# A change to a kernel

A Trainium2 kernel in Tile. Each change is traced through the code before it is run; then its result is given, and at the end why.

## The inputs

From the reference program:

~~~python
D_MODEL = 1024
BATCH = 1
SEQ = 512
DEPTH = 2
GRID_W = 64
HEAD_DIM = 64
EPS = 1e-6
PLE_DIM = 256
NA_HEADS = 16
NA_WIDTH = NA_HEADS * HEAD_DIM
NA_WIN_ROWS = 8
NA_WIN_COLS = 16
NA_QCOLS = 16
NA_KCOLS = 32
DIL_PAIRS = ((128, 1), (512, 4), (2048, 16))
DIL_HEADS_PER_GROUP = 8
DIL_HEADS = DIL_HEADS_PER_GROUP * len(DIL_PAIRS)
DIL_WIDTH = DIL_HEADS * HEAD_DIM
DIL_OUT_WIDTH = DIL_HEADS_PER_GROUP * HEAD_DIM
ROPE_THETA = 500000.0
ROPE_DIM = HEAD_DIM // 4
SSM_INNER = 1536
SSM_HEAD_DIM = 64
SSM_HEADS = SSM_INNER // SSM_HEAD_DIM
SSM_GROUPS = 4
SSM_STATE = 128
SSM_CONV = 5
SSM_CHUNK = 128
SSM_CONV_DIM = SSM_INNER + 2 * SSM_GROUPS * SSM_STATE
IN_SPLITS = (NA_WIDTH, NA_WIDTH, NA_WIDTH, NA_WIDTH,
             DIL_WIDTH, DIL_WIDTH, DIL_WIDTH, DIL_OUT_WIDTH,
             SSM_CONV_DIM, SSM_INNER, 2 * SSM_HEADS,
             D_MODEL, D_MODEL, D_MODEL)
IN_WIDTH = sum(IN_SPLITS)
kernel_name = 'hybrid_natten_dilated_ssd_encoder'
~~~

The reference program's inputs, by name, type and shape:

~~~text
x: float32 [1, 512, 1024]
p: float32 [2, 1, 512, 256]
norm_w: float32 [2, 1024]
w_in: float32 [2, 1024, 16432]
na_rpb: float32 [2, 16, 15, 31]
conv_w: float32 [2, 5, 2560]
conv_b: float32 [2, 2560]
a_log: float32 [2, 2, 24]
dt_bias: float32 [2, 2, 24]
d_skip: float32 [2, 24]
ssm_norm_w: float32 [2, 1536]
w_oa: float32 [2, 1024, 1024]
w_ob: float32 [2, 512, 1024]
w_oc: float32 [2, 1536, 1024]
w_out: float32 [2, 1024, 1024]
ple_norm_w: float32 [2, 1024]
w_ple: float32 [2, 256, 1024]
w_ple_gate: float32 [2, 1024, 1024]
final_norm_w: float32 [1024]
~~~

## The kernel

This version passes the check below. Parts that the changes do not touch are left out, as marked.

~~~python
import heapq
from contextlib import ExitStack
import numpy as np
import concourse.bacc as bacc
import concourse.bass as bass
import concourse.tile as tile
from concourse import mybir
from concourse.bass_utils import run_bass_kernel_spmd
F32 = mybir.dt.float32
F32R = mybir.dt.float32r
AF = mybir.ActivationFunctionType
ALU = mybir.AluOpType
DEPTH = 2
S = 512
D = 1024
KT = D // 128
EPS = 1e-6
NEG = -1e30
QA, KA, VA, GA = 0, 1024, 2048, 3072
QB, KB, VB, GB = 4096, 5632, 7168, 8704
XBC, ZC, DTC = 9216, 11776, 13312
UA, UB, UC = 13360, 14384, 15408
V_NORM, V_PLE, V_SSM, V_CB, V_CW, V_DS, V_FIN, V_DTB, V_ALOG = 0, 8, 16, 28, 48, 148, 160, 168, 169
NV = 170
C_ID, C_ONE, C_EPS, C_MF, C_MB, C_RST = 0, 128, 256, 257, 385, 513
C_D1, C_D2, C_D0, C_ROTC, C_ROTS = 1025, 1153, 1281, 1537, 2049
NC_ = 2561
NBLK = 184
class Lazy:
    def __init__(self, base, ops=(), box=None, axes=None):
        self.base, self.ops, self.box, self.axes = base, ops, box, axes
    def _next(self, method, *args, **kw):
        return Lazy(self.base, self.ops + ((method, args, kw),), self.box)
    def __getitem__(self, idx):
        nxt = Lazy(self.base, self.ops + (("__getitem__", (idx,), {}),), self.box)
        if self.axes is None:
            return nxt
        tup = idx if isinstance(idx, tuple) else (idx,)
        box, axes = list(self.box), []
        for j, ax in enumerate(self.axes):
            if j >= len(tup):
                axes.append(ax)
                continue
            d, (o, n, st) = tup[j], box[ax]
            if isinstance(d, int):
                box[ax] = (o + d * st, 1, st)
            else:
                r = range(n)[d]
                lo, hi = (min(r[0], r[-1]), max(r[0], r[-1])) if len(r) else (0, 0)
                if abs(r.step) == 1 or st == 1:
                    box[ax] = (o + lo * st, hi - lo + 1, st)
                axes.append(ax)
        nxt.box = tuple(box)
        nxt.axes = axes if all(not isinstance(t, slice) or t.step in (None, 1) for t in tup) else None
        return nxt
    def rearrange(self, *a, **k):
        return self._next("rearrange", *a, **k)
    def bitcast(self, *a):
        nxt = self._next("bitcast", *a)
        nxt.axes = self.axes
        return nxt
    def unsqueeze(self, *a):
        return self._next("unsqueeze", *a)
    def to_broadcast(self, *a):
        return self._next("to_broadcast", *a)
    def partition_broadcast(self, *a):
        return self._next("partition_broadcast", *a)
    def real(self):
        ap = self.base.make()
        for m, a, k in self.ops:
            ap = getattr(ap, m)(*a, **k)
        return ap
class LazyTile(Lazy):
    def __init__(self, pool, shape, dtype, kw):
        self.pool, self.shape, self.dtype, self.kw = pool, list(shape), dtype, kw
        self.tile = None
        self.left = 0
        self.tag = (pool.name, kw["tag"]) if "tag" in kw else None
        super().__init__(self, (), tuple((0, n, 1) for n in shape), list(range(len(shape))))
    def make(self):
        if self.tile is None:
            self.tile = self.pool.pool.tile(self.shape, self.dtype, **self.kw)
        return self.tile
class LazyPool:
    def __init__(self, pool, name, space):
        self.pool, self.name, self.space = pool, name, space
        self.caps = {}
    def tile(self, shape, dtype, **kw):
        t = LazyTile(self, shape, dtype, kw)
        if t.tag:
            self.caps[t.tag] = kw["bufs"]
        return t
class Node:
    __slots__ = ("i", "eng", "method", "args", "kw", "tiles", "pred", "succ", "cost", "new", "dma", "table", "fetch", "issue",
                 "npred", "ready", "done", "rank")
LATENCY = {"PE": {"PE": 0.0, "*": 197.0}, "ACT": {"ACT": 63.0, "PE": 271.0, "POOL": 159.0, "*": 142.0},
           "DVE": {"DVE": 127.0, "PE": 287.0, "POOL": 155.0, "*": 128.0},
           "POOL": {"POOL": 102.0, "PE": 203.0, "*": 75.0}, "SP": {"*": 0.0}}
RELEASE = {"tensor": 197.0, "scalar": 271.0, "vector": 287.0, "gpsimd": 203.0}
QUEUE = {"sync": "SP", "scalar": "ACT", "gpsimd": "POOL", "vector": "DVE", "tensor": "PE"}
FLEX = {"either": ("vector", "gpsimd")}
def latency(a, b):
    if a.dma:
        return 160.0 if b.eng == "tensor" else 0.0
    row = LATENCY[QUEUE[a.eng]]
    return row.get(QUEUE.get(b.eng), row["*"])
def scattered(ap):
    if not isinstance(ap, Lazy):
        return False
    names = [m for m, a, k in ap.ops]
    return (ap.base.pool.space != bass.MemoryType.DRAM and ap.box[0][1] < 128) or "to_broadcast" in names or names == [
        "rearrange", "__getitem__"]
def cost(n, eng):
    args = list(n.args) + list(n.kw.values())
    lazy = [v for v in args if isinstance(v, Lazy)]
    out = n.kw.get("out", n.kw.get("out_", n.args[0] if n.args else None))
    if not isinstance(out, Lazy):
        out = lazy[0]
    free = 1
    for o, k, s in out.box[1:]:
        free *= k
    if n.dma:
        return 4.0 * free * out.box[0][1] / 360.0
    if eng == "tensor":
        if n.method == "transpose":
            return 107.0
        if lazy[1].base.dtype == F32R:
            return (0.418 * free + 13.5) * (0.6 if lazy[1].box[0][1] == 64 else 1.0)
        if out.box[0][1] <= 64:
            return 54.0 if out.box[0][0] >= 64 else 1.72 * max(free, 64)
        if lazy[1].box[0][1] == 64:
            return 240.0
        return 1.75 * max(free, 124)
    psum = any(v.base.pool.space == bass.MemoryType.PSUM for v in lazy)
    ptr = sum(1 for v in lazy if v.box[1:] and all(k == 1 for o, k, s in v.box[1:]))
    if eng == "scalar":
        return (51 if psum else 93) + 93 * ptr + free / 1.2
    if eng == "vector":
        if n.method == "reciprocal":
            return 64 + 6.27 * free
        if n.method == "tensor_tensor_reduce":
            ptr = 0
        half = n.method in ("tensor_copy", "tensor_scalar", "memset") and not psum
        return (64 + 61 * ptr + (free / 2 if half else free)) / 0.96
    if n.method == "memset":
        return 60 + free / 1.2
    if n.method == "tensor_copy":
        return 280 + free / 1.2
    if n.method == "tensor_mul" and any(v.box[-1][1] == 1 for v in lazy):
        return 1000.0
    return 160 + 2.08 * free
class Recorder:
    QUEUE = QUEUE
    def __init__(self, nc):
        self.real = nc
        self.nodes = []
        self.hist = {}
        self.pools = []
        self.floor = 0
    def __getattr__(self, name):
        if name not in self.QUEUE and name not in FLEX:
            raise AttributeError(name)
        return RecEngine(self, name)
    def pool(self, pool, name, space=None):
        p = LazyPool(pool, name, space)
        self.pools.append(p)
        return p
    @staticmethod
    def overlap(a, b):
        for (o, n, s), (p, m, t) in zip(a, b):
            if o + (n - 1) * s < p or p + (m - 1) * t < o:
                return False
        return True
    def add(self, eng, method, args, kw):
        n = Node()
        n.i, n.eng, n.method, n.args, n.kw = len(self.nodes), eng, method, args, kw
        n.dma = method == "dma_start"
        n.fetch = n.dma and isinstance(kw["out"], Lazy) and kw["out"].base.pool.space != bass.MemoryType.DRAM
        named = dict(kw)
        outs = [named[k] for k in ("out", "out_", "accum_out") if k in named]
        rest = [v for k, v in named.items() if k not in ("out", "out_", "accum_out")]
        pos = list(args)
        if "out" not in named and "out_" not in named:
            outs.append(pos.pop(0))
        rest += pos
        n.pred, n.succ, n.tiles = {}, [], {}
        for group, wr in ((rest, False), (outs, True)):
            for ap in group:
                if not isinstance(ap, Lazy):
                    continue
                t = ap.base
                n.tiles[t] = n.tiles.get(t, False) or wr
                whole = t.pool.space == bass.MemoryType.PSUM
                h = self.hist.setdefault(t, [])
                for (m, box, w) in h:
                    if (w or wr) and m is not n and (whole or self.overlap(box, ap.box)):
                        n.pred[m] = True
                if wr and (whole or all(o == 0 and k == sz for (o, k, s), sz in zip(ap.box, t.shape))):
                    h[:] = [x for x in h if x[0] is n]
                h.append((n, ap.box, wr))
        n.issue = 625.0 if n.dma and any(scattered(v) for v in (kw["out"], kw["in_"])) else 450.0
        n.table = None
        if method == "activation":
            f = args[2]
            n.table = "sqrt" if f == AF.Sqrt else "exp" if f in (AF.Exp, AF.Tanh) else None
        self.nodes.append(n)
    def emit(self, tc):
        order = self.schedule()
        with tc.manual_schedule():
            for n in order:
                f = lambda v: v.real() if isinstance(v, Lazy) else v
                getattr(getattr(self.real, n.eng), n.method)(*[f(a) for a in n.args],
                                                             **{k: f(v) for k, v in n.kw.items()})
    WINDOW = 2500
    AHEAD = 600
    def schedule(self):
        nodes = self.nodes
        free, used = {}, {}
        for p in self.pools:
            free.update(p.caps)
        first, last = {}, {}
        for n in nodes:
            for t in n.tiles:
                first.setdefault(t, n.i)
                last[t] = n.i
        self.caps = dict(free)
        self.live = {k: np.zeros(len(nodes) + 1, np.int32) for k in free}
        for t, i in first.items():
            if t.tag:
                self.live[t.tag][i:last[t] + 1] += 1
        over = {k: int(v.max()) for k, v in self.live.items() if v.max() > free[k]}
        assert not over, over
        seen = set()
        for n in nodes:
            n.new = []
            n.npred = len(n.pred)
            n.ready = 0.0
            for m in n.pred:
                m.succ.append(n)
            for t, wr in n.tiles.items():
                t.left += 1
                if t not in seen:
                    seen.add(t)
                    if t.tag:
                        n.new.append(t)
        avail = {q: [] for q in self.QUEUE}
        wait = {q: [] for q in self.QUEUE}
        for n in nodes:
            if n.npred == 0:
                for e in FLEX.get(n.eng, (n.eng,)):
                    heapq.heappush(avail[e], n.i)
        clock = dict.fromkeys(self.QUEUE, 0.0)
        busy = dict.fromkeys(self.QUEUE, 0.0)
        dge = dma = now = 0.0
        table, drain = None, False
        events, order = [], []
        front = 0
        scheduled = [False] * len(nodes)
        while len(order) < len(nodes):
            progress = False
            while scheduled[front]:
                front += 1
            for q in avail:
                if clock[q] > now:
                    continue
                w, av = wait[q], avail[q]
                while w and w[0][0] <= now:
                    heapq.heappush(av, heapq.heappop(w)[1])
                skipped, n = [], None
                while av:
                    i = av[0]
                    if i > front + self.WINDOW:
                        break
                    heapq.heappop(av)
                    if scheduled[i]:
                        continue
                    if not (nodes[i].dma and i > front + self.AHEAD) and self.fits(nodes[i], free, front):
                        n = nodes[i]
                        break
                    skipped.append(i)
                    if len(skipped) > 24:
                        break
                for i in skipped:
                    heapq.heappush(av, i)
                if n is None:
                    continue
                progress = True
                scheduled[n.i] = True
                order.append(n)
                n.eng = q
                n.cost = cost(n, q)
                for t in n.new:
                    free[t.tag] -= 1
                    self.live[t.tag][front:n.i] += 1
                if n.dma:
                    if q == "gpsimd":
                        begun = clock[q] = now + 1000.0
                    else:
                        begun = dge = max(dge, now) + n.issue
                        clock[q] = dge if q == "sync" else now + 400.0
                    dma = max(dma, begun + 650.0) + n.cost
                    n.done = dma + (910.0 if n.fetch else 1500.0)
                else:
                    c = n.cost
                    if n.table and n.table != table:
                        table = n.table
                        c += 1283.0
                    if q == "tensor":
                        half = n.cost in (54.0, 1.72 * 128)
                        c += 84.0 if drain and not half else 0.0
                        drain = half
                    clock[q] = n.done = now + c
                    busy[q] += c
                heapq.heappush(events, (n.done + (0.0 if n.dma else RELEASE[q]), n.i, 1))
                heapq.heappush(events, (clock[q], n.i, 0))
                for s in n.succ:
                    s.ready = max(s.ready, n.done + latency(n, s))
                    s.npred -= 1
                    if s.npred == 0:
                        for e in FLEX.get(s.eng, (s.eng,)):
                            heapq.heappush(wait[e], (s.ready, s.i))
                        heapq.heappush(events, (s.ready, s.i, 0))
                if front < len(nodes) and scheduled[front]:
                    break
            if progress:
                continue
            if not events:
                raise RuntimeError(f"no schedule at {front} {nodes[front].method} {free}")
            now = events[0][0]
            while events and events[0][0] <= now:
                _, i, kind = heapq.heappop(events)
                if kind:
                    for t in nodes[i].tiles:
                        t.left -= 1
                        if t.left == 0 and t.tag:
                            free[t.tag] += 1
                            self.live[t.tag][front:last[t] + 1] -= 1
        self.length, self.busy = now, busy
        return order
    def fits(self, n, free, front):
        if not n.new:
            return True
        need = {}
        for t in n.new:
            need[t.tag] = need.get(t.tag, 0) + 1
        for k, v in need.items():
            if free[k] < v or (front < n.i and self.live[k][front:n.i].max() + v > self.caps[k]):
                return False
        return True
class RecEngine:
    def __init__(self, rec, name):
        self.rec, self.name = rec, name
    def __getattr__(self, method):
        return lambda *a, **k: self.rec.add(self.name, method, a, k)
class Emit:
    def __init__(self, nc, tc, A, ctx):
        self.nc, self.tc, self.A = nc, tc, A
        self.plan = [[] for _ in range(DEPTH)]
        self.nblk = 0
        self.uid = 0
        spaces = {bass.MemoryType.PSUM: "PSUM", bass.MemoryType.DRAM: "DRAM"}
        P = lambda **k: nc.pool(ctx.enter_context(tc.tile_pool(**k)), k["name"], spaces.get(k.get("space")))
        self.cp = P(name="cp", bufs=1)
        self.wp = P(name="wp", bufs=2)
        self.hp = P(name="hp", bufs=8)
        self.tp = P(name="tp", bufs=1)
        self.pp = P(name="pp", bufs=1, space=bass.MemoryType.PSUM)
        self.dp = P(name="dp", bufs=2, space=bass.MemoryType.DRAM)
    def name(self, s):
        self.uid += 1
        return f"{s}_{self.uid}"
    NT = 55
    def t(self, shape=(128, 512), dtype=F32, nm="t"):
        return self.tp.tile(list(shape), dtype, tag="t", bufs=self.NT, name=self.name(nm))
    def small(self, shape, nm="sm", bufs=12):
        return self.tp.tile(list(shape), F32, tag="small", bufs=bufs, name=self.name(nm))
    def ps(self, tag, shape=(128, 512)):
        bufs = {"pj": 3, "sc": 2, "tr": 2, "av": 1}[tag]
        return self.pp.tile(list(shape), F32, tag=tag, bufs=bufs, name=self.name(tag))
    def fetch(self, raw, spec, ncols):
        idx = self.nblk
        self.nblk += 1
        self.plan[self.layer].append(spec)
        self.nc.sync.dma_start(out=raw[:, :ncols], in_=self.A["wt"][self.layer, idx][:, :ncols])
    def block(self, spec, ncols):
        nc = self.nc
        raw = self.wp.tile([128, 1024], F32, tag="raw", bufs=3, name=self.name("raw"))
        self.fetch(raw, spec, ncols)
        hi = self.wp.tile([128, 1024], F32R, tag="whi", bufs=3, name=self.name("whi"))
        lo = self.wp.tile([128, 1024], F32R, tag="wlo", bufs=3, name=self.name("wlo"))
        nc.scalar.copy(hi[:, :ncols], raw[:, :ncols])
        nc.vector.tensor_sub(lo[:, :ncols], raw[:, :ncols], hi.bitcast(F32)[:, :ncols])
        return hi, lo
    def mm3(self, ps, w, off, width, r, start, stop):
        nc = self.nc
        hi, lo = w
        rh, rl = r
        a, b = hi[:, off:off + width], lo[:, off:off + width]
        nc.tensor.matmul(ps, a, rh, start=start, stop=False)
        nc.tensor.matmul(ps, a, rl, start=False, stop=False)
        nc.tensor.matmul(ps, b, rh, start=False, stop=stop)
    def proj(self, arr, col, tokens=slice(0, S)):
        w = self.block([(arr, 128 * k, list(range(col, col + 128))) for k in range(KT)], KT * 128)
        ps = self.ps("pj", (128, tokens.stop - tokens.start))
        for k in range(KT):
            self.mm3(ps, w, 128 * k, 128, self.rhs(k, tokens), k == 0, k == KT - 1)
        return ps
    def rhs(self, k, tokens=slice(0, S)):
        return self.hh[k][:, tokens], self.hl[k][:, tokens]
    def vproj(self, arr, col, lhs):
        nc = self.nc
        w = [self.block([(arr, 128 * k, list(range(col, col + 256))) for k in range(4 * half, 4 * half + 4)], 1024)
             for half in range(2)]
        out = []
        for j in range(2):
            v = self.t((128, 2, 256), nm="v")
            pst = [self.ps("pj", (128, 256)) for _ in range(2)]
            for k in range(KT):
                hi, lo = w[k // 4]
                c = slice(256 * (k % 4), 256 * (k % 4) + 256)
                for i in range(2):
                    lh, ll = self.hh[k][:, lhs[2 * j + i]], self.hl[k][:, lhs[2 * j + i]]
                    nc.tensor.matmul(pst[i], lh, hi[:, c], start=k == 0, stop=False)
                    nc.tensor.matmul(pst[i], lh, lo[:, c], start=False, stop=False)
                    nc.tensor.matmul(pst[i], ll, hi[:, c], start=False, stop=k == KT - 1)
            for i in range(2):
                nc.scalar.copy(v[:, i], pst[i])
            out.append(v)
        return out
    def vproj_wide(self, cols):
        nc = self.nc
        pst = [self.ps(tag) for tag in ("pj", "pj", "tr", "av")]
        for b in range(4):
            hi, lo = self.block([("w_in", 128 * k, list(range(c, c + 256))) for k in (2 * b, 2 * b + 1) for c in cols],
                                1024)
            for t in range(4):
                for j in range(2):
                    k = 2 * b + j
                    w = slice(512 * j, 512 * j + 512)
                    lh, ll = self.hh[k][:, t:S:4], self.hl[k][:, t:S:4]
                    nc.tensor.matmul(pst[t], lh, hi[:, w], start=k == 0, stop=False)
                    nc.tensor.matmul(pst[t], ll, hi[:, w], start=False, stop=False)
                    nc.tensor.matmul(pst[t], lh, lo[:, w], start=False, stop=k == KT - 1)
        out = []
        for t in range(4):
            v = self.t((128, 2, 256), nm="v")
            nc.scalar.copy(v.rearrange("p g d -> p (g d)"), pst[t])
            out.append(v)
        return out
    def square_sum(self, parts, x, last=False, eng=None):
        nc = self.nc
        sq = self.t(nm="sq")
        nc.scalar.activation(sq, x, AF.Square)
        if parts and not last:
            nc.vector.tensor_add(parts[0], parts[0], sq)
        else:
            parts.append(sq)
    def rstd(self, parts, n, chunks=4):
        nc = self.nc
        col = self.ps("sc", (128, chunks))
# ... lines 461 to 467 left out
        r = self.ps("sc", (128, chunks, 128))
        for c in range(chunks):
            nc.tensor.matmul(r[:, c], std[:, c:c + 1].to_broadcast([128, 128]), self.ident, start=True, stop=True)
        return r.rearrange("p c l -> p (c l)")
    def split(self, hi, lo, src, scale=1.0):
        nc = self.nc
        if isinstance(scale, float) and scale == 1.0:
            nc.scalar.copy(hi, src)
            nc.vector.tensor_sub(lo, src, hi.bitcast(F32))
        else:
            nc.scalar.activation(hi, src, AF.Copy, scale=scale)
            nc.vector.scalar_tensor_tensor(lo, src, scale, hi.bitcast(F32), ALU.mult, ALU.subtract)
    def alloc_h(self, nm):
        return ([self.hp.tile([128, 576], F32R, tag="hh", bufs=8, name=self.name(nm + "h")) for _ in range(8)],
                [self.hp.tile([128, 576], F32R, tag="hl", bufs=8, name=self.name(nm + "l")) for _ in range(8)])
    def ypair(self):
        return self.t(dtype=F32R, nm="yh"), self.t(dtype=F32R, nm="yl")
    def vec(self, c, n=1, p=128):
        return self.vt[0:p, c:c + n]
    def silu2(self, ps):
        nc = self.nc
        zz = self.t(nm="zz")
        nc.scalar.copy(zz, ps)
        th = self.t(nm="th")
        nc.scalar.activation(th, ps, AF.Tanh, scale=0.5)
        nc.vector.scalar_tensor_tensor(zz, th, 1.0, zz, ALU.add, ALU.mult)
        return zz
    def constants(self):
        self.cst = [(a, b, self.cp.tile([128, b - a], F32, name=f"consts_{i}"))
                    for i, (a, b) in enumerate(((0, C_MF), (C_MF, C_D1), (C_D1, NC_)))]
        def c(o, n):
            return next(t[:, o - a:o - a + n] for a, b, t in self.cst if a <= o < b)
# ... lines 500 to 509 left out
    def load_constants(self, i):
        if self.layer == 0:
            a, b, t = self.cst[i]
            self.nc.sync.dma_start(out=t, in_=self.A["cst"][:, a:b])
    def load_x(self):
        self.x, self.ss = [], []
        for m in range(8):
            x = self.t(nm="x")
            self.nc.sync.dma_start(out=x, in_=self.A["xT"][128 * m:128 * m + 128, :])
            self.x.append(x)
        for m in range(8):
            self.square_sum(self.ss, self.x[m], m == 7, self.nc.vector)
    def embed_load(self):
        nc = self.nc
        pe = []
        for k in range(2):
            pr = self.t(nm="pr")
            nc.sync.dma_start(out=pr, in_=self.A["pT"][self.layer, 128 * k:128 * k + 128, :])
            ph = self.t(dtype=F32R, nm="ph")
            pl = self.t(dtype=F32R, nm="pl")
            self.split(ph, pl, pr)
            pe.append((ph, pl))
        self.pwd = self.dp.tile([8, 128, S], F32, tag="pwd", bufs=2, name=self.name("pwd"))
        blocks = [(m0, nm, self.block([("w_ple", 128 * k, list(range(128 * m, 128 * m + 128)))
                                       for m in range(m0, m0 + nm) for k in range(2)], 256 * nm))
                  for m0, nm in ((0, 2), (2, 2), (4, 4))]
        self.embed_steps = [(pe, w, m0, mm) for m0, nm, w in blocks for mm in range(nm)]
    def embed(self, steps):
        nc = self.nc
        for pe, w, m0, mm in steps:
            ps = self.ps("pj")
            for k in range(2):
                self.mm3(ps, w, 256 * mm + 128 * k, 128, pe[k], k == 0, k == 1)
            t = self.t(nm="pw")
            nc.scalar.copy(t, ps)
            self.late.append((self.pwd[m0 + mm], t))
    def norm_h(self):
        nc = self.nc
        r = self.rstd(self.ss, D)
        self.hh, self.hl = self.alloc_h("h")
        if self.layer:
            self.xd = self.dp.tile([8, 128, S], F32, tag="xd", bufs=1, name=self.name("xd"))
        else:
            self.xd = self.A["xT"].rearrange("(m p) s -> m p s", p=128)
        for k in range(8):
            h = self.t(nm="hn")
            nc.vector.scalar_tensor_tensor(h, self.x[k], self.vec(V_NORM + k), r, ALU.mult, ALU.mult)
            nc.scalar.copy(self.hh[k][:, 0:S], h)
            nc.vector.tensor_sub(self.hl[k][:, 0:S], h, self.hh[k][:, 0:S].bitcast(F32))
            nc.scalar.copy(self.hh[k][:, S:576], self.hh[k].bitcast(F32)[:, 0:64])
            nc.scalar.copy(self.hl[k][:, S:576], self.hl[k].bitcast(F32)[:, 0:64])
            if self.layer:
                self.late.append((self.xd[k], self.x[k]))
        self.x = None
    def dt_rows(self):
        nc = self.nc
        cols = ([DTC + i for i in range(24)] + [-1] * 8) * 1 + [DTC + 24 + i for i in range(24)] + [-1] * 8
        raw = self.wp.tile([128, 1024], F32, tag="raw", bufs=3, name=self.name("raw"))
        self.fetch(raw, [("w_in", 128 * k, cols) for k in range(KT)], 512)
        w = self.wp.tile([128, 1024], F32R, tag="whi", bufs=3, name=self.name("whi"))
        part = lambda t, i: t.rearrange("p (k i c) -> p k i c", i=2, c=64)[:, :, i]
        rv = raw[:, 0:512].rearrange("p (k c) -> p k c", c=64)
        nc.scalar.copy(part(w, 0), rv)
        nc.vector.tensor_sub(part(w, 1), rv, part(w.bitcast(F32), 0))
        ps = self.ps("pj")
        for k in range(KT):
            for i, r in enumerate(self.rhs(k)):
                nc.tensor.matmul(ps, w[:, 128 * k:128 * k + 128], r, start=k == 0 and i == 0, stop=k == KT - 1 and i == 1)
        R = (64, S)
        xr = self.t(R, nm="dx")
# ... lines 580 to 584 left out
        w = self.t(R, nm="dw")
        nc.vector.tensor_scalar(w, u, 2.0, None, ALU.add)
        nc.vector.reciprocal(w, w)
        nc.vector.tensor_mul(w, w, u)
# ... lines 589 to 592 left out
        for k in range(7, 0, -1):
            nc.vector.scalar_tensor_tensor(q, q, 1.0 / (2 * k + 1), w2, ALU.add, ALU.mult)
        nc.vector.scalar_tensor_tensor(q, q, 1.0, w, ALU.add, ALU.mult)
        dt = self.t(R, nm="dt")
        nc.vector.tensor_scalar(xr, xr, 0.0, None, ALU.max)
        nc.vector.scalar_tensor_tensor(dt, q, 2.0, xr, ALU.mult, ALU.add)
        na = self.small((64, 1), "na")
        nc.scalar.activation(na, self.vec(V_ALOG, 1, 64), AF.Exp)
# ... lines 601 to 604 left out
        nc.vector.tensor_tensor_scan(out=ac[0:32], data0=self.rst[0:32], data1=a[0:32], initial=0.0,
                                     op0=ALU.mult, op1=ALU.add)
        nc.vector.tensor_tensor_scan(out=ac[32:64, ::-1], data0=self.rst[32:64, ::-1], data1=a[32:64, ::-1],
                                     initial=0.0, op0=ALU.mult, op1=ALU.add)
        cf = self.t(R, nm="cf")
        acv = ac.rearrange("p (c l) -> p c l", c=4)
        cfv = cf.rearrange("p (c l) -> p c l", c=4)
        for lo, e in ((0, 127), (32, 0)):
            nc.vector.tensor_sub(cfv[lo:lo + 32], acv[lo:lo + 32, :, e:e + 1].to_broadcast([32, 4, 128]),
                                 acv[lo:lo + 32])
        nc.scalar.activation(cf, cf, AF.Exp)
        nc.vector.tensor_mul(cf, cf, dt)
        eac = self.t(R, nm="eac")
        nc.scalar.activation(eac, ac, AF.Exp)
        el = self.small((64, 4), "el")
        for lo, e in ((0, 127), (32, 0)):
            nc.scalar.activation(el[lo:lo + 32].unsqueeze(2), acv[lo:lo + 32, :, e:e + 1], AF.Exp)
        self.acd = self.dp.tile([64, S], F32, tag="acd", bufs=2, name=self.name("acd"))
        self.ead = self.dp.tile([64, S], F32, tag="ead", bufs=2, name=self.name("ead"))
        eld = self.dp.tile([64, 4], F32, tag="eld", bufs=2, name=self.name("eld"))
# ... lines 625 to 627 left out
        self.dec = self.tp.tile([128, 64, 4], F32, tag="dec", bufs=1, name=self.name("dec"))
# ... lines 629 to 631 left out
        for nm, src in (("acT", ac), ("dtT", dt), ("cfT", cf)):
# ... lines 633 to 635 left out
            o = self.tp.tile([128, 4, 64], F32, tag=nm, bufs=1, name=self.name(nm))
# ... lines 637 to 639 left out
    def conv(self, i):
        nc = self.nc
        pj = self.proj("w_in", XBC + 128 * i)
        W = lambda k: self.cwh[:, 20 + 5 * i + k:20 + 5 * i + k + 1]
# ... lines 644 to 656 left out
    def transpose4(self, src):
        nc = self.nc
        tr = self.ps("tr", (128, 4, 128))
        for c in range(4):
            nc.tensor.transpose(tr[:, c], src[:, 128 * c:128 * c + 128], self.ident)
        o = self.t((128, 4, 128), nm="tT")
        nc.scalar.copy(o, tr)
        return o
    def ssm_group(self, g):
        nc = self.nc
        B = self.conv(12 + g)
        C = self.conv(16 + g)
        cb = self.ps("sc", (128, 4, 128))
# ... lines 670 to 679 left out
    def ssm_pair(self, p, C, cbf, cbb, Bt):
# ... lines 681 to 685 left out
        for d in range(2):
# ... lines 687 to 691 left out
            st = self.ps("sc", (128, 3, 128))
# ... lines 693 to 695 left out
            E = self.t((128, 3, 128), nm="ent")
# ... lines 697 to 724 left out
        yd = self.ps("av", (128, 4, 128))
# ... lines 726 to 737 left out
            yo = self.ps("sc", (128, 3, 128))
# ... lines 739 to 747 left out
        self.yc.append((yh, yl))
    def out_c(self, half):
        nc = self.nc
        for m in range(8):
# ... lines 752 to 761 left out
    def gate_c(self):
        nc = self.nc
        r = self.t(nm="rc")
        nc.scalar.copy(r, self.rstd(self.ssc, 1536))
        for m in range(8):
            ps = self.proj("w_in", UC + 128 * m)
            th = self.t(nm="uth")
            nc.scalar.activation(th, ps, AF.Tanh, scale=0.5)
            nc.vector.scalar_tensor_tensor(th, th, 1.0, r, ALU.add, ALU.mult)
            nc.vector.tensor_mul(self.acc[m], self.acc[m], th)
    def rotary(self, ps, apart):
        nc = self.nc
        q = self.t((128, 4, 128) if apart else (128, S), nm="rq")
        sh = self.t((128, 4, 128) if apart else (128, S), nm="rs")
        view = (lambda t: t.rearrange("p (m t) -> p t m", t=4)) if apart else (lambda t: t)
        nc.scalar.copy(q, view(ps))
        flat = (lambda t: t.rearrange("p t m -> p (t m)")) if apart else (lambda t: t)
        nc.vector.stream_shuffle(out=flat(sh), in_=flat(q), mask=self.shuf)
        nc.vector.tensor_mul(q, q, view(self.rotc))
        nc.vector.tensor_mul(sh, sh, view(self.rots))
        nc.vector.tensor_add(q, q, sh)
        return q
    def dil_half(self, hf):
        nc = self.nc
        st = self.tp.tile([128, 2, 4, 100], F32, tag="st", bufs=1, name=self.name("st"))
# ... lines 787 to 790 left out
        O = {}
        Z = {}
        for pp in range(2):
            P = 2 * hf + pp
# ... lines 795 to 800 left out
                av = self.ps("av", (128, 4, 128))
# ... lines 802 to 830 left out
        M = self.t((4, S), nm="M")
# ... lines 832 to 840 left out
        fd = self.dp.tile([3, 4, S], F32, tag="fd", bufs=2, name=self.name("fd"))
# ... lines 842 to 844 left out
        for pp in range(2):
# ... lines 846 to 856 left out
    STATS = [[(0, 32 * g) for g in range(3)], [(0, 96), (1, 0), (1, 32)]]
    def stats(self, st, g, hl):
        (a, x), (b, y) = self.STATS[0][g], self.STATS[1][g]
        return (lambda t: st[:, a, t, x + hl:x + hl + 1]), (lambda t: st[:, b, t, y + hl:y + hl + 1])
    def scores(self, pair, q, k, kl):
        nc = self.nc
        sc = [self.ps("sc", (128, 2, 256)) for _ in range(2)]
        for h in range(2):
            for ii in range(2):
                nc.tensor.matmul(sc[h][:, ii], q(h, pair, ii), k(h, pair, ii), start=ii == 0, stop=False)
        for ii in range(2):
            for h in range(2):
                own = slice(64 * h, 64 * h + 64)
                nc.tensor.matmul(sc[h][:, ii], q(h, pair, ii)[own], kl(pair, ii, own), start=False, stop=ii == 1)
        return sc
    def turn(self, p):
        nc = self.nc
        tr = self.ps("tr", (128, 4, 128))
        pv = p.rearrange("p a (c k) -> p (a c) k", k=128) if p.shape[1] == 2 else p
        for c in range(4):
            nc.tensor.transpose(tr[:, c], pv[:, c], self.ident)
        pt = self.t((128, 4, 128), nm="pt")
        nc.scalar.copy(pt, tr)
        return pt
    def dil_near(self, q, k, kl, st, hl):
        nc = self.nc
        base = (0, 64, 192, 256)
# ... lines 884 to 913 left out
        return pts
    def dil_pair(self, g, q, k, st, hl):
        nc = self.nc
        sc = [self.ps("sc", (128, 4, 128)) for _ in range(2)]
# ... lines 918 to 934 left out
    def gate_add(self, m, col, arr, ys, block=None):
        nc = self.nc
        th = self.t(nm="uth")
        nc.scalar.activation(th, self.proj("w_in", col + 128 * m), AF.Tanh, scale=0.5)
        w, off = block()
        ps = self.ps("pj")
        for k in range(len(ys)):
            self.mm3(ps, w, off + 128 * k, 128, ys[k], k == 0, k == len(ys) - 1)
        nc.vector.scalar_tensor_tensor(th, th, 1.0, ps, ALU.add, ALU.mult)
        nc.vector.tensor_add(self.acc[m], self.acc[m], th)
    def merge_b(self):
        for m2 in range(4):
            hold = {}
            def blk(m):
                if m % 2 == 0:
                    hold["w"] = self.block([("w_ob", 128 * k, list(range(128 * mm, 128 * mm + 128)))
                                            for mm in (m, m + 1) for k in range(4)], 1024)
                return hold["w"], 512 * (m % 2)
            for m in (2 * m2, 2 * m2 + 1):
                self.gate_add(m, UB, "w_ob", self.yb, lambda: blk(m))
    def na_unit(self, u):
        nc = self.nc
        vn = self.vproj("w_in", VA + 256 * u, [slice(128 * t, 128 * t + 128) for t in range(4)])
        vd = self.dp.tile([S, 256], F32, tag="vd", bufs=2, name=self.name("vd"))
# ... lines 959 to 961 left out
        V = {}
# ... lines 963 to 967 left out
        for pp in range(2):
            P = 2 * u + pp
# ... lines 970 to 974 left out
            av = self.ps("av", (128, 4, 128))
# ... lines 976 to 987 left out
            self.ya.append((yh, yl))
    def stack(self, qp, kp, scale=1.0, perm=lambda t: t, view=lambda t: t, eng=None):
        nc = self.nc
        eng = eng or nc.vector
# ... lines 992 to 1012 left out
    BAND = (0, 8, 24, 32)
    def na_pair(self, q, k, kl, P):
# ... lines 1015 to 1019 left out
        for h in range(2):
            bt = self.tp.tile([128, 3, 256], F32, tag="nb", bufs=2, name=self.name("nb"))
# ... lines 1022 to 1049 left out
    def merge_a(self):
        for m in range(8):
            self.gate_add(m, UA, "w_oa", self.ya, lambda: (self.block(
                [("w_oa", 128 * k, list(range(128 * m, 128 * m + 128))) for k in range(8)], 1024), 0))
    def tail(self):
        nc = self.nc
        mh, ml = self.alloc_h("m")
        for m in range(8):
            self.split(mh[m][:, 0:S], ml[m][:, 0:S], self.acc[m], 0.5)
        self.hh, self.hl = mh, ml
        self.x, self.ss = [], []
        g2 = []
        for m in range(8):
# ... lines 1063 to 1068 left out
            yh, yl = self.ypair()
            self.split(yh, yl, x, self.vec(V_PLE + m))
            self.x.append(x)
            g2.append((yh, yl))
        r = self.t(nm="r2")
        nc.scalar.copy(r, self.rstd(self.ss, D))
        self.hh, self.hl = [g[0] for g in g2], [g[1] for g in g2]
        last = self.layer == DEPTH - 1
        for c in [slice(0, 256), slice(256, 512)] if last else [slice(0, 512)]:
            self.ss = []
            for m in range(8):
                self.ple_gate(m, c, r, not last)
            if last:
                self.final(c)
    def ple_gate(self, m, c, r, halve):
# ... lines 1084 to 1089 left out
        sq = self.t((128, n), nm="sq")
        for o in ((0, n // 2), (n // 2, n)) if halve and m == 7 else ((0, n),):
            o = slice(*o)
            x = self.x[m][:, c.start + o.start:c.start + o.stop]
            nc.vector.tensor_mul(th[:, o], ps[:, o], r[:, c.start + o.start:c.start + o.stop])
            nc.scalar.activation(th[:, o], th[:, o], AF.Tanh, scale=0.5)
            nc.vector.scalar_tensor_tensor(th[:, o], th[:, o], 1.0, pw[:, o], ALU.add, ALU.mult)
            nc.vector.scalar_tensor_tensor(x, th[:, o], 0.5, x, ALU.mult, ALU.add)
            nc.scalar.activation(sq[:, o], x, AF.Square)
        if self.ss and m < 7:
            nc.vector.tensor_add(self.ss[0], self.ss[0], sq)
        else:
            self.ss.append(sq)
    def final(self, c):
        nc = self.nc
        n = c.stop - c.start
        r = self.rstd(self.ss, D, n // 128)
        for m in range(0, 8, 2):
            o = self.t((128, 2, n), nm="out")
            for i in range(2):
                nc.vector.scalar_tensor_tensor(o[:, i], self.x[m + i][:, c], self.vec(V_FIN + m + i), r,
                                               ALU.mult, ALU.mult)
            nc.sync.dma_start(out=self.A["outT"][128 * m:128 * m + 256, c].rearrange("(i p) s -> p i s", p=128), in_=o)
    def stores(self):
        for dst, src in self.late:
            self.nc.gpsimd.dma_start(out=dst, in_=src)
        self.load_constants(2)
    ORDER = ("N0 L S0 N1 S1 N2 S2 O0 S3 O1 G D0 N3 D1 A B",
             "N0 L S0 N1 S1 N2 S2 O0 S3 O1 G D0 N3 D1 A B")
    def run(self):
        nc = self.nc
        self.shuf = list(range(8, 16)) + list(range(0, 8)) + list(range(16, 32))
        self.layer = 0
        self.constants()
        for layer in range(DEPTH):
            self.layer = layer
            self.nblk = 0
            self.vt = self.tp.tile([128, NV], F32, tag="vt", bufs=2, name=self.name("vt"))
            self.late = []
            self.embed_load()
            if layer == 0:
                self.load_x()
            self.load_constants(0)
            nc.sync.dma_start(out=self.vt, in_=self.A["vec"][layer])
            self.cwh = self.tp.tile([128, 120], F32, tag="cwh", bufs=1, name=self.name("cwh"))
            nc.vector.tensor_scalar(self.cwh, self.vec(V_CB, 120), 0.5, None, ALU.mult)
            self.norm_h()
            self.embed(self.embed_steps)
            self.load_constants(1)
            self.ssc, self.yc, self.acc, self.yb, self.ya = [], [], [], [], []
            self.dt_rows()
            step = {"S": self.ssm_group, "O": self.out_c, "D": self.dil_half, "N": self.na_unit,
                    "L": self.stores, "G": self.gate_c, "B": self.merge_b, "A": self.merge_a}
            for s in self.ORDER[layer].split():
                step[s[0]](*[int(c) for c in s[1:]])
            self.tail()
def constants():
# ... lines 1147 to 1155 left out
    c[:, C_D2:C_D2 + 128] = np.where(i[None] % 4 == i[:, None] % 4, 0.0, NEG)
    inv = np.float32(500000.0) ** (-np.arange(0, 16, 2, dtype=np.float32) / np.float32(16))
    ang = np.arange(S, dtype=np.float32)[:, None] * inv.astype(np.float32)[None, :]
    cos, sin = np.cos(ang).T, np.sin(ang).T
    for o in (0, 64):
# ... lines 1161 to 1216 left out
def build():
    nc = bacc.Bacc("TRN2", target_bir_lowering=False, num_devices=1)
    A = {}
    for n, shape in (("xT", (D, S)), ("pT", (DEPTH, 256, S)), ("wt", (DEPTH, NBLK, 128, 1024)),
                     ("vec", (DEPTH, 128, NV)), ("nab", (DEPTH, 16, 128, 3, 256)), ("cst", (128, NC_))):
        A[n] = nc.dram_tensor(n, shape, F32, kind="ExternalInput").ap()
    A["outT"] = nc.dram_tensor("outT", (D, S), F32, kind="ExternalOutput").ap()
    with tile.TileContext(nc) as tc, ExitStack() as ctx:
        rec = Recorder(nc)
        e = Emit(rec, tc, A, ctx)
        e.run()
        rec.emit(tc)
    nc.finalize()
    return nc, e.plan
def prepare(a, plan):
    return {
        "xT": np.ascontiguousarray(a["x"][0].T),
        "pT": np.ascontiguousarray(a["p"][:, 0].transpose(0, 2, 1)),
        "wt": pack(a, plan),
        "vec": vectors(a),
        "nab": na_bias(a["na_rpb"]),
        "cst": constants(),
    }
def kernel(**inputs):
    a = {k: np.asarray(v) for k, v in inputs.items()}
    nc, plan = build()
    assert max(len(p) for p in plan) == NBLK, [len(p) for p in plan]
    arrays = prepare(a, plan)
    r = run_bass_kernel_spmd(nc, [arrays], core_ids=[0])
    return np.ascontiguousarray(r.results[0]["outT"].T)[None]
~~~

## The check

Each version is built for the chip and then run in the instruction-level simulator with its race detector on. The run must end, and the outputs must be finite and agree with the reference within bounds. A version can fail by a data race, a semaphore race, a deadlock, NaN or inf, wrong values, a read of memory that it has not written, or a refusal by the build. The simulator fills memory that was never written with NaN and refuses most reads of bytes that still belong to an earlier tile. Tile gives a tile its slot at its first write; tiles of one tag take their slots in the order in which the code first writes them, while other ready work may be reordered; a deadlock over slots is found when the kernel is built.

## Change 1, to the kernel above

~~~diff
--- before.py
+++ after.py
@@ -91,8 +91,8 @@
             self.caps[t.tag] = kw["bufs"]
         return t
 class Node:
-    __slots__ = ("i", "eng", "method", "args", "kw", "tiles", "pred", "succ", "cost", "new", "dma", "table", "fetch", "issue",
-                 "npred", "ready", "done", "rank")
+    __slots__ = ("i", "eng", "method", "args", "kw", "tiles", "pred", "succ", "cost", "dma", "table", "fetch", "issue",
+                 "npred", "ready", "done", "rank", "split", "drain", "mode")
 LATENCY = {"PE": {"PE": 0.0, "*": 197.0}, "ACT": {"ACT": 63.0, "PE": 271.0, "POOL": 159.0, "*": 142.0},
            "DVE": {"DVE": 127.0, "PE": 287.0, "POOL": 155.0, "*": 128.0},
            "POOL": {"POOL": 102.0, "PE": 203.0, "*": 75.0}, "SP": {"*": 0.0}}
@@ -125,11 +125,11 @@
         if n.method == "transpose":
             return 107.0
         if lazy[1].base.dtype == F32R:
-            return (0.418 * free + 13.5) * (0.6 if lazy[1].box[0][1] == 64 else 1.0)
+            return 111.0 if lazy[1].box[0][1] == 64 else 0.418 * free + 13.5
         if out.box[0][1] <= 64:
             return 54.0 if out.box[0][0] >= 64 else 1.72 * max(free, 64)
         if lazy[1].box[0][1] == 64:
-            return 240.0
+            return 136.0
         return 1.75 * max(free, 124)
     psum = any(v.base.pool.space == bass.MemoryType.PSUM for v in lazy)
     ptr = sum(1 for v in lazy if v.box[1:] and all(k == 1 for o, k, s in v.box[1:]))
@@ -175,6 +175,9 @@
         n = Node()
         n.i, n.eng, n.method, n.args, n.kw = len(self.nodes), eng, method, args, kw
         n.dma = method == "dma_start"
+        n.split = False
+        n.drain = eng != "tensor" and any(isinstance(v, Lazy) and v.base.pool.space == bass.MemoryType.PSUM
+                                          for v in list(args) + list(kw.values()))
         n.fetch = n.dma and isinstance(kw["out"], Lazy) and kw["out"].base.pool.space != bass.MemoryType.DRAM
         named = dict(kw)
         outs = [named[k] for k in ("out", "out_", "accum_out") if k in named]
@@ -198,12 +201,18 @@
                 if wr and (whole or all(o == 0 and k == sz for (o, k, s), sz in zip(ap.box, t.shape))):
                     h[:] = [x for x in h if x[0] is n]
                 h.append((n, ap.box, wr))
+        n.mode = None
+        if eng == "tensor":
+            w = args[1]
+            n.mode = ("half" if w.box[0][1] == 64 else "pair" if args[0].box[0][1] == 64 else
+                      "wide" if w.base.dtype == F32R else "full")
         n.issue = 625.0 if n.dma and any(scattered(v) for v in (kw["out"], kw["in_"])) else 450.0
         n.table = None
         if method == "activation":
             f = args[2]
             n.table = "sqrt" if f == AF.Sqrt else "exp" if f in (AF.Exp, AF.Tanh) else None
         self.nodes.append(n)
+        return n
     def emit(self, tc):
         order = self.schedule()
         with tc.manual_schedule():
@@ -211,6 +220,8 @@
                 f = lambda v: v.real() if isinstance(v, Lazy) else v
                 getattr(getattr(self.real, n.eng), n.method)(*[f(a) for a in n.args],
                                                              **{k: f(v) for k, v in n.kw.items()})
+    EARLY = 300
+    DRAIN = 60
     WINDOW = 2500
     AHEAD = 600
     def schedule(self):
@@ -230,29 +241,25 @@
                 self.live[t.tag][i:last[t] + 1] += 1
         over = {k: int(v.max()) for k, v in self.live.items() if v.max() > free[k]}
         assert not over, over
-        seen = set()
+        self.first, self.placed = first, set()
         for n in nodes:
-            n.new = []
             n.npred = len(n.pred)
+            n.rank = n.i - (self.EARLY if n.split else self.DRAIN if n.drain else 0)
             n.ready = 0.0
             for m in n.pred:
                 m.succ.append(n)
             for t, wr in n.tiles.items():
                 t.left += 1
-                if t not in seen:
-                    seen.add(t)
-                    if t.tag:
-                        n.new.append(t)
         avail = {q: [] for q in self.QUEUE}
         wait = {q: [] for q in self.QUEUE}
         for n in nodes:
             if n.npred == 0:
                 for e in FLEX.get(n.eng, (n.eng,)):
-                    heapq.heappush(avail[e], n.i)
+                    heapq.heappush(avail[e], (n.rank, n.i))
         clock = dict.fromkeys(self.QUEUE, 0.0)
         busy = dict.fromkeys(self.QUEUE, 0.0)
         dge = dma = now = 0.0
-        table, drain = None, False
+        table, mode = None, None
         events, order = [], []
         front = 0
         scheduled = [False] * len(nodes)
@@ -265,11 +272,12 @@
                     continue
                 w, av = wait[q], avail[q]
                 while w and w[0][0] <= now:
-                    heapq.heappush(av, heapq.heappop(w)[1])
+                    i = heapq.heappop(w)[1]
+                    heapq.heappush(av, (nodes[i].rank, i))
                 skipped, n = [], None
                 while av:
-                    i = av[0]
-                    if i > front + self.WINDOW:
+                    r, i = av[0]
+                    if r > front + self.WINDOW:
                         break
                     heapq.heappop(av)
                     if scheduled[i]:
@@ -281,7 +289,7 @@
                     if len(skipped) > 24:
                         break
                 for i in skipped:
-                    heapq.heappush(av, i)
+                    heapq.heappush(av, (nodes[i].rank, i))
                 if n is None:
                     continue
                 progress = True
@@ -289,9 +297,10 @@
                 order.append(n)
                 n.eng = q
                 n.cost = cost(n, q)
-                for t in n.new:
+                for t in self.new(n):
+                    self.placed.add(t)
                     free[t.tag] -= 1
-                    self.live[t.tag][front:n.i] += 1
+                    self.live[t.tag][front:first[t]] += 1
                 if n.dma:
                     if q == "gpsimd":
                         begun = clock[q] = now + 1000.0
@@ -306,9 +315,8 @@
                         table = n.table
                         c += 1283.0
                     if q == "tensor":
-                        half = n.cost in (54.0, 1.72 * 128)
-                        c += 84.0 if drain and not half else 0.0
-                        drain = half
+                        c += 0.0 if n.mode == mode else 45.0 if {n.mode, mode} == {"wide", "full"} else 95.0
+                        mode = n.mode
                     clock[q] = n.done = now + c
                     busy[q] += c
                 heapq.heappush(events, (n.done + (0.0 if n.dma else RELEASE[q]), n.i, 1))
@@ -338,15 +346,16 @@
         self.length, self.busy = now, busy
         return order
     def fits(self, n, free, front):
-        if not n.new:
-            return True
-        need = {}
-        for t in n.new:
+        need, until = {}, {}
+        for t in self.new(n):
             need[t.tag] = need.get(t.tag, 0) + 1
+            until[t.tag] = max(until.get(t.tag, 0), self.first[t])
         for k, v in need.items():
-            if free[k] < v or (front < n.i and self.live[k][front:n.i].max() + v > self.caps[k]):
+            if free[k] < v or (front < until[k] and self.live[k][front:until[k]].max() + v > self.caps[k]):
                 return False
         return True
+    def new(self, n):
+        return [t for t in n.tiles if t.tag and t not in self.placed]
 class RecEngine:
     def __init__(self, rec, name):
         self.rec, self.name = rec, name
@@ -388,8 +397,9 @@
         self.fetch(raw, spec, ncols)
         hi = self.wp.tile([128, 1024], F32R, tag="whi", bufs=3, name=self.name("whi"))
         lo = self.wp.tile([128, 1024], F32R, tag="wlo", bufs=3, name=self.name("wlo"))
-        nc.scalar.copy(hi[:, :ncols], raw[:, :ncols])
-        nc.vector.tensor_sub(lo[:, :ncols], raw[:, :ncols], hi.bitcast(F32)[:, :ncols])
+        for n in (nc.scalar.copy(hi[:, :ncols], raw[:, :ncols]),
+                  nc.vector.tensor_sub(lo[:, :ncols], raw[:, :ncols], hi.bitcast(F32)[:, :ncols])):
+            n.split = True
         return hi, lo
     def mm3(self, ps, w, off, width, r, start, stop):
         nc = self.nc
@@ -556,8 +566,6 @@
             nc.vector.scalar_tensor_tensor(h, self.x[k], self.vec(V_NORM + k), r, ALU.mult, ALU.mult)
             nc.scalar.copy(self.hh[k][:, 0:S], h)
             nc.vector.tensor_sub(self.hl[k][:, 0:S], h, self.hh[k][:, 0:S].bitcast(F32))
-            nc.scalar.copy(self.hh[k][:, S:576], self.hh[k].bitcast(F32)[:, 0:64])
-            nc.scalar.copy(self.hl[k][:, S:576], self.hl[k].bitcast(F32)[:, 0:64])
             if self.layer:
                 self.late.append((self.xd[k], self.x[k]))
         self.x = None
@@ -1111,11 +1119,14 @@
                                                ALU.mult, ALU.mult)
             nc.sync.dma_start(out=self.A["outT"][128 * m:128 * m + 256, c].rearrange("(i p) s -> p i s", p=128), in_=o)
     def stores(self):
+        nc = self.nc
+        for h in self.hh + self.hl:
+            nc.scalar.copy(h[:, S:576], h.bitcast(F32)[:, 0:64])
         for dst, src in self.late:
             self.nc.gpsimd.dma_start(out=dst, in_=src)
         self.load_constants(2)
-    ORDER = ("N0 L S0 N1 S1 N2 S2 O0 S3 O1 G D0 N3 D1 A B",
-             "N0 L S0 N1 S1 N2 S2 O0 S3 O1 G D0 N3 D1 A B")
+    ORDER = ("N0 L S0 N1 S1 N2 S2 O0 S3 N3 O1 G D0 D1 A B",
+             "N0 L S0 N1 S1 N2 S2 O0 S3 N3 O1 G D0 D1 A B")
     def run(self):
         nc = self.nc
         self.shuf = list(range(8, 16)) + list(range(0, 8)) + list(range(16, 32))
~~~

### Trace

1. The hunks, in order.
 - `Node.__slots__`: drops `new`, adds `split`, `drain`, `mode`.
 - `cost`: two matmul estimates change, to 111.0 and 136.0.
 - `add`: sets `split`, `drain`, `mode`, and returns the node.
 - `schedule`: ready heaps hold `(rank, i)`; rank is `i-300` for split nodes and `i-60` for non-tensor nodes that touch PSUM. `n.new` becomes `self.new(n)`, from `first` and `placed`. The PE switch charge goes by `mode`.
 - `fits`: takes its range up to `until`, the largest `first[t]`.
 - `block`: marks its copy and subtraction as split (tags `raw`, `whi`, `wlo`, 3 slots each).
 - `norm_h`/`stores`: 16 copies into columns 512:576 of `hh`/`hl` move to step L.
 - `ORDER`: N3 moves ahead of O1, G and D0 (tag `t`, 55 slots; the weight plan).

2. Names. `RecEngine.__getattr__` returns `lambda *a, **k: self.rec.add(...)`, and `add` now ends `return n`, so `n.split = True` lands on a Node with that slot. Both uses of `n.new`, in the placing loop and in `fits`, are replaced. `self.new` is a real method of Recorder, so `__getattr__` is not reached. `first` and `placed` are set before the first call to `fits`. `n.mode` reads `args[0]` and `args[1]`; every printed tensor call passes them by position, for example `nc.tensor.matmul(ps, a, rh, start=start, stop=False)` and `nc.tensor.transpose(tr[:, c], src[...], self.ident)`. A `to_broadcast` weight is still a Lazy with `base` and `box`. No name fault appears.

3. Costs. They feed only the simulated clock and thus the emission order. Dependences come from `n.pred`, and a successor enters a heap only at `npred == 0`. A wrong estimate cannot break an order. Closed.

4. Can rank emit a consumer before its producer? A split copy at i=1000 gets rank 700, yet it enters `wait` only after its fetch DMA is scheduled, and it is popped when `ready` has passed. The subtraction reads `hi`, so the copy is its predecessor. Emission therefore stays a topological order of recorded dependences, and Tile builds semaphores from that emission. PSUM boxes count as `whole`, so writes to a bank keep program order against all its other accesses, accumulation groups included.

5. Can slots be over-given? Take two writers of disjoint columns of one tile, at i=500 (first) and i=510. Suppose 510 is ready first. `new(510)` now includes the tile, `free` drops by one, and `live[front:500]` rises. When 500 comes, the tile is in `placed`, so there is no second charge. An unplaced tile means its first user is unscheduled, so `front <= first[t]` and the range is sound. Release lowers `live[front:last+1]`, which matches the recorded range plus the early part. The emission order always holds a free slot at each first touch, so a slot wait points to instructions emitted earlier; no cycle over slots arises.

6. Can `schedule` get stuck, raising "no schedule"? The front node must remain reachable. Formerly it had the smallest index in its heap; now lower ranks may precede it, and the scan gives up after more than 24 skipped nodes. Split copies that are ready need a fetched `raw`: at most 3. Subtractions need a filled `whi`: at most 3. Drain nodes ahead of it lie within 60 indices, and to be skipped they must be ready, read one of 8 PSUM tiles, and lack a slot. Printed PSUM readers need about one new tile each, so about ten in all, well below 25. For the front itself, its unplaced tiles have `first[t] == front`, so the `live` test is bypassed and only `free` counts; the early-placement test at every earlier index kept that slot available. The `WINDOW` test passes since rank is at most front. Closed as far as printed lines show.

7. Moved columns 512:576. Who reads them before L? In `run`, between `norm_h` and L come `embed` (operands `pe`), `dt_rows` (`self.rhs(k)`, columns 0:512) and N0. N0's printed projection uses `slice(128 * t, 128 * t + 128)`, ending at 512; `proj` defaults to `slice(0, S)`. `tail` uses 0:512 and its own tiles. Parts of `na_unit` are left out. The probable readers of columns past 512 are in the dilated steps, after L.

8. The moved copies. `h.bitcast(F32)[:, 0:64]` keeps base and box (0,64), overlapping the 0:S write, so the predecessor is recorded for `hl` (vector) as for `hh` (scalar). The output box (512,64) is disjoint. Bytes and dtype are as formerly, SBUF to SBUF on ScalarE. At L, `self.hh` is the list `norm_h` made in that layer; `tail` replaces it only later. Readers in D overlap box 512:576 and depend on the copies. NaN from unwritten columns is excluded for printed reads.

9. `ORDER`. N0 to N3 still run in sequence, so `self.ya` has the same order for `merge_a`. `hh` is valid through D. `acc` comes from O0, which stays before O1; NA appends only to `ya`. The plan is appended as `fetch` is called and `pack` gets that plan, so weights follow the new order; the block count is unchanged.

10. Tag `t` live count, asserted by `assert not over`. At D1: acc 8, ya 16, yb from D0, the same as formerly. D0 now has ya 16 instead of 12, still no more than D1's persistent set. At N3: acc 8, ya 12 growing to 16, yc for six pairs 12 tiles, a squared sum or so: about 34 to 38, plus N locals. Some 17 slots remain for `v` (2), stacks, scores and turns. `na_unit`, `na_pair`, `stack` and `out_c` are partly left out, so this total cannot be formed. Nothing printed exceeds 55.

11. DRAM and single-slot tags. `vd` has 2 slots, each unit's lifetime ends within the unit; `dec`, `acT` and the like end at S3 as formerly. SBUF sizes and the eight PSUM banks (3+2+2+1) are unchanged.

12. Weighing. No certain fault appears. The riskiest new access is a read of `hh[:, 512:576]`, closed by `[slice(128 * t, 128 * t + 128) for t in range(4)]` in the one NA unit before L. The residual doubt is the 55-slot assertion at N3, which would be a build refusal. The forecast is a pass.

Verdict before the run: it passes the check (chance of passing: 85 in 100).

### Result

The version passed the check. It also gave the right result on a Trainium2 chip.

## Why change 1 passed

A near version deadlocked:

~~~text
DeadlockException: Deadlock detected!
Tile raw_1143_5497 (needed by I-5498, InstDMACopy from kernel.py::221) is waiting for a slot of tag 'raw' of pool 'wp' (bufs=3); all of that tag's slots are held by raw_1131_5285, raw_1135_5374, raw_1139_5419.
[cut]
~~~

From that version to this one:

~~~diff
--- before.py
+++ after.py
@@ -92,5 +92,5 @@
         return t
 class Node:
-    __slots__ = ("i", "eng", "method", "args", "kw", "tiles", "pred", "succ", "cost", "new", "dma", "table", "fetch", "issue",
+    __slots__ = ("i", "eng", "method", "args", "kw", "tiles", "pred", "succ", "cost", "dma", "table", "fetch", "issue",
                  "npred", "ready", "done", "rank", "split", "drain", "mode")
 LATENCY = {"PE": {"PE": 0.0, "*": 197.0}, "ACT": {"ACT": 63.0, "PE": 271.0, "POOL": 159.0, "*": 142.0},
@@ -242,7 +242,6 @@
         over = {k: int(v.max()) for k, v in self.live.items() if v.max() > free[k]}
         assert not over, over
-        seen = set()
+        self.first, self.placed = first, set()
         for n in nodes:
-            n.new = []
             n.npred = len(n.pred)
             n.rank = n.i - (self.EARLY if n.split else self.DRAIN if n.drain else 0)
@@ -252,8 +251,4 @@
             for t, wr in n.tiles.items():
                 t.left += 1
-                if t not in seen:
-                    seen.add(t)
-                    if t.tag:
-                        n.new.append(t)
         avail = {q: [] for q in self.QUEUE}
         wait = {q: [] for q in self.QUEUE}
@@ -303,7 +298,8 @@
                 n.eng = q
                 n.cost = cost(n, q)
-                for t in n.new:
+                for t in self.new(n):
+                    self.placed.add(t)
                     free[t.tag] -= 1
-                    self.live[t.tag][front:n.i] += 1
+                    self.live[t.tag][front:first[t]] += 1
                 if n.dma:
                     if q == "gpsimd":
@@ -351,13 +347,14 @@
         return order
     def fits(self, n, free, front):
-        if not n.new:
-            return True
-        need = {}
-        for t in n.new:
+        need, until = {}, {}
+        for t in self.new(n):
             need[t.tag] = need.get(t.tag, 0) + 1
+            until[t.tag] = max(until.get(t.tag, 0), self.first[t])
         for k, v in need.items():
-            if free[k] < v or (front < n.i and self.live[k][front:n.i].max() + v > self.caps[k]):
+            if free[k] < v or (front < until[k] and self.live[k][front:until[k]].max() + v > self.caps[k]):
                 return False
         return True
+    def new(self, n):
+        return [t for t in n.tiles if t.tag and t not in self.placed]
 class RecEngine:
     def __init__(self, rec, name):
~~~

The easiest place to break is the slot count in `schedule`, which must match what Tile does: a tile takes its slot at its first write in emission order. The change reorders ready work by `rank`, so a later toucher of a tile, such as one writing other columns, can be emitted before the node with index `first[t]`.

The near version put each tile in `n.new` of its first toucher in program order. If another toucher went first, Tile took a slot while `free` and `live` still showed it unused. `fits` could then admit an instruction for which no slot existed.

Here `self.new(n)` charges whichever toucher is emitted first, `self.placed.add(t)` prevents a second charge, and `until` runs the check up to the largest `first[t]` instead of to `n.i`.

The near run ended with `raw_1143_5497` waiting while three `raw` tiles held all `bufs=3`. A `raw` tile is itself first written by its fetch, on which every reader depends. So the miscounted tile is likely of another tag, with the copies that would free `raw` stuck behind an instruction waiting for that slot. The message is cut and names no such tile. The rule comes from the code and the stated slot rule; the two versions differ only in this bookkeeping.

The earlier passing kernel also used `n.new`. Its heaps popped by index, which orders only nodes of one engine that are ready together, so the same reversal was not ruled out there; its pass shows only that no deadlock came of it.

The trace in hindsight. The forecast was right. Step 5 decided it: its two writers at 500 and 510 are the case that `self.new(n)` handles and `n.new` miscounts. Step 12 nevertheless ranked the read of `hh[:, 512:576]` as riskiest, where the near run points to the slot count. Step 7's placing of the readers past column 512 in the dilated steps, and step 10's total at N3, rested on left-out lines; so did step 6's bound on skipped nodes in part. The pass settles that the `assert not over, over` check holds with N3 moved, that the schedule does not get stuck, and that the moved columns are written in time in the simulator; the chip run gave the right result as well.

To carry over. When a change reorders emission under a hand-kept slot count, check that a tile is charged at whichever access is emitted first, not at its first access in program order. A deadlock message may name a tag other than the miscounted one.
